# A change to a kernel

A Trainium2 kernel in Tile. Each change is traced through the code before it is run; then its result is given, and at the end why.

## The inputs

From the reference program:

~~~python
D_MODEL = 1024
BATCH = 1
SEQ = 256
DEPTH = 4
N_MIXERS = 3
N_RET = (DEPTH + 2) // 3
N_MOBA = (DEPTH + 1) // 3
N_DIFF = DEPTH // 3
RET_HEADS = 4
RET_DK = D_MODEL // RET_HEADS
RET_DV = 2 * RET_DK
RET_CHUNK = 128
ROPE_BASE = 10000.0
ATTN_HEADS = 16
HEAD_DIM = D_MODEL // ATTN_HEADS
MOBA_BLOCK = 256
MOBA_TOPK = 3
MOBA_Q_CHUNK = 16
DIFF_HEADS = ATTN_HEADS // 2
DIFF_V_DIM = 2 * HEAD_DIM
ATTN_Q_BLOCK = 128
REL_BUCKETS = 32
REL_MAX_EXACT = REL_BUCKETS // 2
REL_MAX_DISTANCE = 1024
D_FF = 4 * D_MODEL
EPS = 1e-6
NEG = -1e30
kernel_name = "hybrid_retention_moba_diffattn_trunk"
_drawn_inputs = setup_inputs
def setup_inputs(seed: int = 0) -> dict:
    key = jax.random.key(seed)
    ks = jax.random.split(key, 18)
    def nrm(k, shape, scale):
        return jax.random.normal(k, shape, jnp.float32) * scale
    D = D_MODEL
    ret_in = 2 * RET_HEADS * RET_DK + 2 * RET_HEADS * RET_DV
    return {
        "x": nrm(ks[0], (BATCH, SEQ, D), 1.0),
        "rel_bias": nrm(ks[1], (REL_BUCKETS, ATTN_HEADS), 0.5),
        "norm1": 1.0 + nrm(ks[2], (DEPTH, D), 0.02),
        "norm2": 1.0 + nrm(ks[3], (DEPTH, D), 0.02),
        "w_up": nrm(ks[4], (DEPTH, D, D_FF), D ** -0.5),
        "w_down": nrm(ks[5], (DEPTH, D_FF, D), D_FF ** -0.5),
        "ret_w_in": nrm(ks[6], (N_RET, D, ret_in), D ** -0.5),
        "ret_w_out": nrm(ks[7], (N_RET, RET_HEADS * RET_DV, D), (RET_HEADS * RET_DV) ** -0.5),
        "moba_w_in": nrm(ks[8], (N_MOBA, D, 3 * ATTN_HEADS * HEAD_DIM), D ** -0.5),
        "moba_q_norm": 1.0 + nrm(ks[9], (N_MOBA, HEAD_DIM), 0.02),
        "moba_k_norm": 1.0 + nrm(ks[10], (N_MOBA, HEAD_DIM), 0.02),
        "moba_w_out": nrm(ks[11], (N_MOBA, ATTN_HEADS * HEAD_DIM, D), (ATTN_HEADS * HEAD_DIM) ** -0.5),
        "diff_w_in": nrm(ks[12], (N_DIFF, D, 3 * ATTN_HEADS * HEAD_DIM), D ** -0.5),
        "diff_q_norm": 1.0 + nrm(ks[13], (N_DIFF, HEAD_DIM), 0.02),
        "diff_k_norm": 1.0 + nrm(ks[14], (N_DIFF, HEAD_DIM), 0.02),
        "diff_lambda": nrm(ks[15], (N_DIFF, 4, HEAD_DIM), 0.1),
        "diff_subln": 1.0 + nrm(ks[16], (N_DIFF, DIFF_V_DIM), 0.02),
        "diff_w_out": nrm(ks[17], (N_DIFF, DIFF_HEADS * DIFF_V_DIM, D), (DIFF_HEADS * DIFF_V_DIM) ** -0.5),
    }
def setup_inputs(seed=0):
    import zlib
    import numpy as np
    out = dict(_drawn_inputs(seed))
    spreads = {}
    factors = {'moba_q_norm': 8.0,
     'moba_k_norm': 8.0,
     'diff_q_norm': 8.0,
     'diff_k_norm': 8.0,
     'diff_subln': 8.0}
    for name, (base, spread) in spreads.items():
        noise = np.random.default_rng([zlib.crc32(name.encode()), seed]).standard_normal(out[name].shape)
        drawn = base * np.exp(spread * noise) if base else spread * noise
        out[name] = __import__('jax').numpy.asarray(drawn.astype(out[name].dtype))
    for name, factor in factors.items():
        out[name] = (out[name] * factor).astype(out[name].dtype)
    return out
~~~

## The kernel

This version passes the check below.

~~~python
import math
from contextlib import ExitStack
import numpy as np
import concourse.bass as bass
import concourse.tile as tile
from concourse import mybir
from concourse._compat import with_exitstack
F32 = mybir.dt.float32
F32R = mybir.dt.float32r
I32 = mybir.dt.int32
AF = mybir.ActivationFunctionType
OP = mybir.AluOpType
AX = mybir.AxisListType
P = 128
S = 256
D = 1024
DEPTH = 4
DFF = 4096
KC = D // P
RH, RDK, RDV = 4, 256, 512
AH, HD = 16, 64
NB_REL = 32
EPS = 1e-6
NEG = -1e30
GL = 384
ROWS = 96
@with_exitstack
def trunk(ctx, tc, x_in, rel_bias, norm1, norm2, w_up, w_down, ret_w_in, ret_w_out,
          moba_w_in, moba_q_norm, moba_k_norm, moba_w_out,
          diff_w_in, diff_q_norm, diff_k_norm, diff_lambda, diff_subln, diff_w_out,
          c_ident, c_rd, c_bucket, c_mask, out):
    nc = tc.nc
    PE, ACT, DVE, POOL = nc.tensor, nc.scalar, nc.vector, nc.gpsimd
    PSUM = bass.MemoryType.PSUM
    const = ctx.enter_context(tc.tile_pool(name="const", bufs=1))
    wp = ctx.enter_context(tc.tile_pool(name="wp", bufs=1))
    mp = ctx.enter_context(tc.tile_pool(name="mp", bufs=1))
    pm = ctx.enter_context(tc.tile_pool(name="pm", bufs=4, space=PSUM))
    pa = ctx.enter_context(tc.tile_pool(name="pa", bufs=4, space=PSUM))
    dram = ctx.enter_context(tc.tile_pool(name="dram", bufs=1, space=bass.MemoryType.DRAM))
    ctx.enter_context(tc.manual_schedule())
    NRAW, NPC, LA = 3, 6, 5
    def mm_bank(name):
        return pm.tile([P, 512], F32, tag="mm", name=name)
    def aux_bank(name):
        return pa.tile([P, 512], F32, tag="aux", name=name)
    pending = []
    clock = [0, 0]
    def later(n, fn, *a):
        clock[1] += 1
        pending.append((clock[0] + n, clock[1], fn, a))
    def run_due():
        while True:
            due = sorted(p for p in pending if p[0] <= clock[0])
            if not due:
                return
            p = due[0]
            pending.remove(p)
            p[2](*p[3])
    def tick():
        clock[0] += 1
        run_due()
    specs = []
    def ap2(w, off, dims):
        return bass.AP(tensor=w.tensor, offset=w.offset + off, ap=dims)
    def spec_a(w, base, pitch, c0):
        specs.append((ap2(w, base + c0, [[pitch, P], [P * pitch, 8], [1, 256]]), 8, 256))
    def spec_b(w, base, pitch, c0):
        for kh in range(2):
            specs.append((ap2(w, base + kh * 512 * pitch + c0,
                              [[pitch, P], [P * pitch, 4], [1, 512]]), 4, 512))
    def spec_o(w, base, r0):
        specs.append((ap2(w, base + r0 * D, [[D, P], [P * D, 2], [1, D]]), 2, D))
    def spec_mlp(l):
        def up(s):
            spec_a(w_up, l * D * DFF, DFF, s * 256)
        def down(s):
            spec_o(w_down, l * DFF * D, s * 256)
        up(0)
        for s in range(16):
            if s + 1 < 16:
                up(s + 1)
            down(s)
    for l in range(DEPTH):
        j = l // 3
        if l % 3 == 0:
            pitch, base = 6144, j * D * 6144
            for h in range(RH):
                spec_a(ret_w_in, base, pitch, h * 256)
                spec_a(ret_w_in, base, pitch, 1024 + h * 256)
                spec_b(ret_w_in, base, pitch, 2048 + h * 512)
                spec_b(ret_w_in, base, pitch, 4096 + h * 512)
            for s in range(8):
                spec_o(ret_w_out, j * 2048 * D, s * 256)
        else:
            wi, wo = (moba_w_in, moba_w_out) if l % 3 == 1 else (diff_w_in, diff_w_out)
            for c in (0, 1024, 512, 1536, 2048, 2560):
                spec_b(wi, j * D * 3072, 3072, c)
            for s in range(4):
                spec_o(wo, j * D * D, s * 256)
        spec_mlp(l)
    raws, pieces = {}, {}
    nxt = [0, 0, 0]
    def load_raw():
        i = nxt[0]
        if i >= len(specs):
            return
        nxt[0] += 1
        src, a, b = specs[i]
        raws[i] = wp.tile([P, a, b], F32, tag="raw", name="raw", bufs=NRAW)
        nc.sync.dma_start(raws[i], src)
    def split_piece():
        i = nxt[1]
        r = i // 2
        if r >= len(specs):
            return
        nxt[1] += 1
        _, a, b = specs[r]
        half = raws[r][:, (i % 2) * (a // 2):(i % 2 + 1) * (a // 2), :]
        hi = wp.tile([P, a // 2, b], F32R, tag="hi", name="whi", bufs=NPC)
        lo = wp.tile([P, a // 2, b], F32R, tag="lo", name="wlo", bufs=NPC)
        ACT.activation(hi, half, AF.Copy)
        DVE.tensor_tensor(lo, half, hi.bitcast(F32), op=OP.subtract)
        pieces[i] = (hi, lo)
        if i % 2 == 1:
            load_raw()
    def advance():
        while nxt[1] <= nxt[2] + LA and nxt[1] // 2 < len(specs):
            split_piece()
    def take():
        p = pieces.pop(nxt[2])
        nxt[2] += 1
        return p
    ident = const.tile([P, P], F32, name="ident")
    rows = mp.tile([HD, P], F32, tag="t2k", name="rows", bufs=4)
    X = const.tile([P, 2, D], F32, name="X")
    xf = x_in.rearrange("b s d -> (b s) d")
    ACT.dma_start(ident, c_ident)
    nc.sync.dma_start(X[:, 0, 0:512], xf[0:P, 0:512])
    ACT.dma_start(rows[0:32, :], norm1.rearrange("l (c p) -> (l c) p", p=P))
    nc.sync.dma_start(X[:, 1, 0:512], xf[P:S, 0:512])
    ACT.dma_start(rows[32:64, :], norm2.rearrange("l (c p) -> (l c) p", p=P))
    load_raw()
    for t in range(2):
        nc.sync.dma_start(X[:, t, 512:D], xf[t * P:(t + 1) * P, 512:D])
    for _ in range(1, NRAW):
        load_raw()
    rb = const.tile([NB_REL, AH], F32, name="rb")
    POOL.dma_start(rb, rel_bias)
    rows2 = mp.tile([8, P], F32, tag="t2k", name="rows2", bufs=4)
    POOL.memset(rows2, 0.0)
    for i, w in enumerate((moba_q_norm, moba_k_norm, diff_q_norm, diff_k_norm)):
        for g in range(2):
            POOL.dma_start(rows2[i:i + 1, g * HD:(g + 1) * HD], w)
    POOL.dma_start(rows2[4:5, :], diff_subln)
    W = const.tile([P, HD + 8], F32, name="W")
    wps = aux_bank("wps")
    PE.transpose(wps[:, :HD], rows, ident[:HD, :HD])
    DVE.tensor_copy(W[:, :HD], wps[:, :HD])
    qsc = const.tile([P, 4], F32, name="qsc")
    lam_init = 0.8 - 0.6 * math.exp(-0.3 * 2)
    def head_weights():
        wps2 = aux_bank("wps2")
        PE.transpose(wps2[:, :8], rows2, ident[:8, :8])
        DVE.tensor_copy(W[:, HD:HD + 8], wps2[:, :8])
        DVE.tensor_scalar(qsc[:, 0:1], W[:, 64:65], HD ** -0.5, None, op0=OP.mult)
        DVE.tensor_scalar(qsc[:, 1:2], W[:, 66:67], HD ** -0.5, None, op0=OP.mult)
        DVE.tensor_scalar(qsc[:, 2:3], W[:, 68:69], 1.0 - lam_init, None, op0=OP.mult)
    def wn(l, which, k):
        c = 32 * which + l * KC + k
        return W[:, c:c + 1]
    def small(name, shape):
        return mp.tile(shape, F32, tag="sm_" + name, name=name, bufs=3)
    def rsqrt(y, v, name):
        t = small(name + "_t", list(v.shape))
        DVE.tensor_scalar(y.bitcast(I32), v.bitcast(I32), -0.5, 1597463007.0, op0=OP.mult, op1=OP.add)
        for _ in range(3):
            DVE.tensor_tensor(t, y, y, op=OP.mult)
            DVE.scalar_tensor_tensor(t, t, -0.5, v, op0=OP.mult, op1=OP.mult)
            DVE.scalar_tensor_tensor(y, t, 1.5, y, op0=OP.add, op1=OP.mult)
    junk = const.tile([P, D], mybir.dt.bfloat16, name="junk")
    st = {}
    def norm_new():
        st["hi"] = mp.tile([P, KC, S], F32R, tag="xhi", name="xhi")
        st["lo"] = mp.tile([P, KC, S], F32R, tag="xlo", name="xlo")
    def norm_quarter(l, which, c, t):
        tt = slice(t * P, (t + 1) * P)
        for pair in range(2):
            ps = aux_bank("xt")
            for i in range(2):
                k = c * 4 + pair * 2 + i
                PE.transpose(ps[:, i * P:(i + 1) * P], X[:, t, k * P:(k + 1) * P], ident)
            for i in range(2):
                k = c * 4 + pair * 2 + i
                ACT.activation(st["hi"][:, k, tt], ps[:, i * P:(i + 1) * P], AF.Copy, scale=wn(l, which, k))
            for i in range(2):
                k = c * 4 + pair * 2 + i
                DVE.scalar_tensor_tensor(st["lo"][:, k, tt], ps[:, i * P:(i + 1) * P], wn(l, which, k),
                                         st["hi"][:, k, tt].bitcast(F32), op0=OP.mult, op1=OP.subtract)
    def rms(which):
        ss = small("ss", [P, 2])
        for t in range(2):
            ACT.activation(junk, X[:, t, :], AF.Square, accum_out=ss[:, t:t + 1])
        me = small("me", [P, 2])
        DVE.tensor_scalar(me, ss, 1.0 / D, EPS, op0=OP.mult, op1=OP.add)
        st["me"] = me
        r2 = small("r2", [P, 2])
        DVE.reciprocal(r2, me)
        st["r2"] = r2
        if which == 0:
            r = small("r", [P, 2])
            rsqrt(r, me, "r")
            st["r"] = r
    def passes(ps, ah, al, bh, bl, first, last):
        PE.matmul(ps, lhsT=ah, rhs=bh, start=first, stop=False, skip_group_check=True)
        PE.matmul(ps, lhsT=ah, rhs=bl, start=False, stop=False, skip_group_check=True)
        PE.matmul(ps, lhsT=al, rhs=bh, start=False, stop=last, skip_group_check=True)
    def mm_a(ps, half, first_of_phase=False):
        advance()
        hi, lo = take()
        for m in range(2):
            for kk in range(4):
                k = half * 4 + kk
                passes(ps[:, m * S:(m + 1) * S], hi[:, kk, m * P:(m + 1) * P], lo[:, kk, m * P:(m + 1) * P],
                       st["hi"][:, k, :], st["lo"][:, k, :],
                       half == 0 and m == 0 and kk == 0, half == 1 and m == 1 and kk == 3)
                if first_of_phase and m == 0 and kk == 1:
                    tick()
        tick()
    def mm_b(pst, q, first_of_phase=False):
        advance()
        hi, lo = take()
        for kk in range(2):
            k = q * 2 + kk
            for t in range(2):
                tt = slice(t * P, (t + 1) * P)
                passes(pst[t], st["hi"][:, k, tt], st["lo"][:, k, tt], hi[:, kk, :], lo[:, kk, :],
                       q == 0 and kk == 0, q == 3 and kk == 1)
            if first_of_phase and kk == 0:
                tick()
    QUARTERS = ((0, 0), (0, 1), (1, 0), (1, 1))
    def acc_new():
        st["acc"] = {q: mm_bank("acc") for q in QUARTERS}
    def mm_o(q, piece, src, first, last):
        c, t = q
        hi, lo = piece
        uh, ul = src
        tt = slice(t * P, (t + 1) * P)
        cc = slice(c * 512, (c + 1) * 512)
        passes(st["acc"][q], uh[:, tt], ul[:, tt], hi[:, 0, cc], lo[:, 0, cc], first, last)
    def out_piece(src, first):
        advance()
        pc = take()
        for q in QUARTERS:
            mm_o(q, pc, src, first, False)
        tick()
    def finish(srcs, r2, nxt_norm):
        pcs = [take() for _ in srcs]
        if nxt_norm is not None:
            norm_new()
        for q in QUARTERS:
            for i, (pc, src) in enumerate(zip(pcs, srcs)):
                mm_o(q, pc, src, False, i == len(srcs) - 1)
            c, t = q
            xs = X[:, t, c * 512:(c + 1) * 512]
            ps = st["acc"][q]
            if r2 is None:
                DVE.tensor_tensor(xs, ps, xs, op=OP.add)
            else:
                DVE.scalar_tensor_tensor(xs, ps, r2[:, t:t + 1], xs, op0=OP.mult, op1=OP.add)
            if nxt_norm is None:
                nc.sync.dma_start(out.rearrange("b s d -> (b s) d")[t * P:(t + 1) * P, c * 512:(c + 1) * 512], xs)
            else:
                later(1, norm_quarter, nxt_norm[0], nxt_norm[1], c, t)
            if q != QUARTERS[-1]:
                tick()
        if nxt_norm is not None:
            later(4, rms, nxt_norm[1])
    def mlp(l):
        U = {}
        def act_u(s, ps):
            u = mp.tile([P, 512], F32, tag="t2k", name="u", bufs=4)
            ACT.activation(u, ps, AF.Relu)
            DVE.scalar_tensor_tensor(u, ps, 0.0, u, op0=OP.max, op1=OP.mult)
            uu = mp.tile([P, 4, S], F32R, tag="p4k", name="uu", bufs=6)
            uh, ul = uu[:, 0:2, :], uu[:, 2:4, :]
            uf = u.rearrange("p (m s) -> p m s", m=2)
            ACT.activation(uh, uf, AF.Copy)
            DVE.tensor_tensor(ul, uf, uh.bitcast(F32), op=OP.subtract)
            U[s] = [(uh[:, m, :], ul[:, m, :]) for m in range(2)]
        def up(s):
            ps = aux_bank("up")
            mm_a(ps, 0, s == 0)
            mm_a(ps, 1)
            act_u(s, ps)
        up(0)
        acc = False
        for s in range(16):
            if s + 1 < 16:
                up(s + 1)
            if not acc:
                acc_new()
                acc = True
            if s < 14:
                for m in range(2):
                    out_piece(U[s][m], s == 0 and m == 0)
                del U[s]
            elif s == 14:
                out_piece(U[s][0], False)
            else:
                finish([U[14][1]] + U[15], st["r2"], (l + 1, 0) if l + 1 < DEPTH else None)
    def retention(l):
        OT = {}
        kd = mp.tile([P, 8, S], F32, tag="kd", name="kd")
        ACT.dma_start(kd[:, 0:6, :], c_rd.rearrange("a p s -> p a s"))
        cos_b = kd[:, 0:1, :].to_broadcast([P, 2, S])
        sin_b = kd[:, 1:2, :].to_broadcast([P, 2, S])
        def rotary(ps, dst):
            v = ps.rearrange("p (m s) -> p m s", m=2)
            a = mp.tile([P, 2, S], F32, tag="t2k", name="ra", bufs=4)
            b = mp.tile([P, 2, S], F32, tag="t2k", name="rb_", bufs=4)
            DVE.tensor_tensor(a, v, cos_b, op=OP.mult)
            DVE.tensor_tensor(b, v, sin_b, op=OP.mult)
            DVE.tensor_tensor(dst[:, 0, :], a[:, 0, :], b[:, 1, :], op=OP.subtract)
            DVE.tensor_tensor(dst[:, 1, :], b[:, 0, :], a[:, 1, :], op=OP.add)
        def scores(h, e):
            ps = aux_bank("s")
            qk = e["qk"]
            for jt, (o, n) in enumerate(((0, S), (P, P))):
                c0 = jt * S
                for c in range(2):
                    PE.matmul(ps[:, c0:c0 + n], lhsT=qk[:, 2 + c, jt * P:(jt + 1) * P],
                              rhs=qk[:, c, o:S], start=c == 0, stop=c == 1)
            s = mp.tile([P, GL], F32, tag="pe", name="s", bufs=9)
            for jt, n in ((0, S), (1, P)):
                c0 = jt * S
                DVE.scalar_tensor_tensor(s[:, c0:c0 + n], ps[:, c0:c0 + n], st["r2"][:, jt:jt + 1],
                                         kd[:, 2 + h, :n], op0=OP.mult, op1=OP.mult)
            e["s"] = s
        def av(h, e):
            s, v = e["s"], e["v"]
            o = [aux_bank("o") for _ in range(2)]
            PE.matmul(o[0], lhsT=s[:, 0:P], rhs=v[:, 0, :], start=True, stop=True)
            PE.matmul(o[1], lhsT=s[:, P:S], rhs=v[:, 0, :], start=True, stop=False)
            PE.matmul(o[1], lhsT=s[:, S:GL], rhs=v[:, 1, :], start=False, stop=True)
            so = small("so", [P, 2])
            for t in range(2):
                ACT.activation(junk[:, :512], o[t], AF.Square, accum_out=so[:, t:t + 1])
            m = small("om", [P, 2])
            DVE.tensor_tensor(m, so, st["r2"], op=OP.mult)
            DVE.tensor_scalar(m, m, 1.0 / RDV, EPS, op0=OP.mult, op1=OP.add)
            f = small("of", [P, 2])
            rsqrt(f, m, "of")
            DVE.tensor_tensor(f, f, st["r"], op=OP.mult)
            e["o"], e["f"] = o, f
        def gate(h, e, pst):
            g = mp.tile([P, 2, 512], F32, tag="p4k", name="g", bufs=6)
            for t in range(2):
                r = st["r"][:, t:t + 1]
                ACT.activation(g[:, t, :], pst[t], AF.Sigmoid, scale=r)
                DVE.scalar_tensor_tensor(g[:, t, :], pst[t], r, g[:, t, :], op0=OP.mult, op1=OP.mult)
            e["g"] = g
        def gated(h, e, t):
            go = mp.tile([P, 512], F32, tag="t2k", name="go", bufs=4)
            DVE.scalar_tensor_tensor(go, e["o"][t], e["f"][:, t:t + 1], e["g"][:, t, :],
                                     op0=OP.mult, op1=OP.mult)
            e["go", t] = go
        def to_feat(h, e, t):
            if h not in OT:
                OT[h] = (mp.tile([P, 4, S], F32R, tag="ot%d" % h, name="oh"),
                         mp.tile([P, 4, S], F32R, tag="ol%d" % h, name="ol"))
            ps = aux_bank("oT")
            for i in range(4):
                PE.transpose(ps[:, i * P:(i + 1) * P], e["go", t][:, i * P:(i + 1) * P], ident)
            v = ps.rearrange("p (i s) -> p i s", i=4)
            hi = OT[h][0][:, :, t * P:(t + 1) * P]
            lo = OT[h][1][:, :, t * P:(t + 1) * P]
            ACT.activation(hi, v, AF.Copy)
            DVE.tensor_tensor(lo, v, hi.bitcast(F32), op=OP.subtract)
        for h in range(RH):
            e = {}
            qk = mp.tile([P, 4, S], F32, tag="p4k", name="qk", bufs=6)
            e["qk"] = qk
            for w in range(2):
                ps = aux_bank("qk")
                mm_a(ps, 0, h == 0 and w == 0)
                mm_a(ps, 1)
                rotary(ps, qk[:, 2 * w:2 * w + 2, :])
            later(2, scores, h, e)
            for w in range(2):
                pst = [mm_bank("vg") for _ in range(2)]
                for q in range(4):
                    mm_b(pst, q)
                    tick()
                if w == 0:
                    v = mp.tile([P, 2, 512], F32, tag="p4k", name="v", bufs=6)
                    for t in range(2):
                        ACT.activation(v[:, t, :], pst[t], AF.Copy)
                    e["v"] = v
                    later(1, av, h, e)
                else:
                    gate(h, e, pst)
                    for t in range(2):
                        gated(h, e, t)
                        later(2, to_feat, h, e, t)
        acc_new()
        for c in range(13):
            h, i = divmod(c, 4)
            out_piece((OT[h][0][:, i, :], OT[h][1][:, i, :]), c == 0)
        finish([(OT[3][0][:, i, :], OT[3][1][:, i, :]) for i in (1, 2, 3)], None, (l, 1))
    BT = {}
    def build_bias():
        g = dram.tile([AH, GL], F32, name="gd")
        bk = mp.tile([NB_REL, GL], F32, tag="pe", name="bk", bufs=9)
        POOL.dma_start(bk, c_bucket)
        msk = mp.tile([AH, GL], F32, tag="pe", name="msk", bufs=9)
        POOL.dma_start(msk, bass.AP(tensor=c_mask.tensor, offset=c_mask.offset, ap=[[0, AH], [1, GL]]))
        ps = aux_bank("gps")
        PE.matmul(ps[:AH, :GL], lhsT=rb, rhs=bk, start=True, stop=True)
        gs = mp.tile([AH, GL], F32, tag="pe", name="gs", bufs=9)
        DVE.tensor_tensor(gs, ps[:AH, :GL], msk, op=OP.add)
        POOL.dma_start(g, gs)
        for b in range(4):
            BT[b] = mp.tile([P, 4, S], F32, tag="ot%d" % b if b < 2 else "ol%d" % (b - 2), name="bt")
            POOL.dma_start(BT[b], bass.AP(tensor=g.tensor, offset=g.offset + b * 4 * GL,
                                          ap=[[1, P], [GL, 4], [1, S]]))
    def lambda_full():
        lam = mp.tile([P, 4, HD], F32, tag="pe", name="lam", bufs=9)
        POOL.dma_start(lam, bass.AP(tensor=diff_lambda.tensor, offset=diff_lambda.offset,
                                    ap=[[0, P], [HD, 4], [1, HD]]))
        d = small("ld", [P, 2])
        for i in range(2):
            DVE.scalar_tensor_tensor(junk[:, :HD], lam[:, 2 * i, :], 1.0, lam[:, 2 * i + 1, :],
                                     op0=OP.mult, op1=OP.mult, accum_out=d[:, i:i + 1])
        ACT.activation(d, d, AF.Exp)
        nl = const.tile([P, 1], F32, name="nl")
        DVE.tensor_tensor(nl, d[:, 1:2], d[:, 0:1], op=OP.subtract)
        DVE.tensor_scalar(nl, nl, -lam_init, None, op0=OP.add)
        st["nl"] = nl
    def attention(l):
        diff = l % 3 == 2
        if not BT:
            build_bias()
        QT = [mp.tile([P, 4, S], F32, tag="p4k", name="qT", bufs=6) for _ in range(2)]
        KZ = {}
        if "kz" not in st:
            st["kz"] = mp.tile([P, 4, 2, S], F32, tag="kd", name="kz")
            POOL.memset(st["kz"][0:HD, :, 1, :], 0.0)
            POOL.memset(st["kz"][HD:P, :, 0, :], 0.0)
        KZ[0] = KZ[1] = st["kz"]
        t0 = clock[0]
        def at(tk, fn, *a):
            later(max(t0 + 1 + tk - clock[0], 0), fn, *a)
        V = [mp.tile([P, D], F32, tag="p4k", name="vt", bufs=6) for _ in range(2)]
        OT = [(mp.tile([P, 4, S], F32R, tag="ot%d" % (2 + b), name="oh"),
               mp.tile([P, 4, S], F32R, tag="ol%d" % (2 + b), name="ol")) for b in range(2)]
        if diff:
            lambda_full()
        qs = qsc[:, 1:2] if diff else qsc[:, 0:1]
        ks = W[:, 67:68] if diff else W[:, 65:66]
        PT, SM = {}, {}
        SM0, AV0 = (13, 20), (20, 24)
        def qk_norm(b, isk, pst):
            ss = small("qss", [P, 2, 8])
            m = small("qm", [P, 2, 8])
            em = small("qem", [P, 2])
            DVE.tensor_scalar(em, st["me"], EPS, None, op0=OP.mult)
            for t in range(2):
                sq = mp.tile([P, 512], F32, tag="t2k", name="sq", bufs=4)
                ACT.activation(sq, pst[t], AF.Square)
                DVE.tensor_reduce(ss[:, t, :], sq.rearrange("p (h d) -> p h d", d=HD), axis=AX.X, op=OP.add)
            for t in range(2):
                DVE.tensor_scalar(m[:, t, :], ss[:, t, :], 1.0 / HD, em[:, t:t + 1], op0=OP.mult, op1=OP.add)
            f = small("qf", [P, 2, 8])
            rsqrt(f, m, "qf")
            qn = []
            for t in range(2):
                o = mp.tile([P, 512], F32, tag="t2k", name="qn", bufs=4)
                DVE.tensor_tensor(o.rearrange("p (h d) -> p h d", d=HD),
                                  pst[t].rearrange("p (h d) -> p h d", d=HD),
                                  f[:, t, :].unsqueeze(2).to_broadcast([P, 8, HD]), op=OP.mult)
                qn.append(o)
            later(3, qk_t, b, isk, qn)
        def qk_t(b, isk, qn):
            for t in range(2):
                ps = aux_bank("qkT")
                for i in range(4):
                    PE.transpose(ps[:, i * P:(i + 1) * P], qn[t][:, i * P:(i + 1) * P], ident)
                v = ps.rearrange("p (i s) -> p i s", i=4)
                tt = slice(t * P, (t + 1) * P)
                if isk:
                    ACT.activation(KZ[b][0:HD, :, 0, tt], v[0:HD], AF.Copy, scale=ks[0:HD])
                    DVE.tensor_scalar(KZ[b][HD:P, :, 1, tt], v[HD:P], ks[HD:P], None, op0=OP.mult)
                else:
                    ACT.activation(QT[b][:, :, tt], v, AF.Copy, scale=qs)
            if isk:
                for i in range(4):
                    at(SM0[b] + i, softmax, b, i)
        def softmax(b, i):
            p = b * 4 + i
            nm = small("nm", [P, 2, 2])
            sm = mp.tile([P, 2, 2], F32, tag="smx", name="sm", bufs=12)
            ee = mp.tile([P, 2 * GL], F32, tag="pe", name="e", bufs=9)
            E = [ee[:, 0:S].rearrange("p (h k) -> p h k", h=2), ee[:, S:].rearrange("p (h k) -> p h k", h=2)]
            for qt in range(2):
                n = (qt + 1) * P
                ps = aux_bank("sc").rearrange("p (h k) -> p h k", h=2)
                PE.matmul(ps[:, :, :n], lhsT=QT[b][:, i, qt * P:(qt + 1) * P], rhs=KZ[b][:, i, :, :n],
                          start=True, stop=True)
                e = E[qt]
                for hh in range(2):
                    h = 2 * p + hh
                    DVE.tensor_tensor_reduce(e[:, hh, :], ps[:, hh, :n], BT[h // 4][:, h % 4, n - 1::-1],
                                             -1.0, 3e38, OP.add, OP.min, accum_out=nm[:, qt, hh:hh + 1])
                    ACT.activation(e[:, hh, :], e[:, hh, :], AF.Exp, bias=nm[:, qt, hh:hh + 1], scale=-1.0,
                                   accum_out=sm[:, qt, hh:hh + 1])
            SM[p] = sm
            later(1, probs, p, E, sm)
        def probs(p, E, sm):
            rs = small("rs", [P, 2, 2])
            DVE.reciprocal(rs, sm)
            if diff:
                c = small("dc", [P, 2])
                DVE.scalar_tensor_tensor(c, sm[:, :, 0], st["nl"], rs[:, :, 1], op0=OP.mult, op1=OP.mult)
                for qt in range(2):
                    DVE.scalar_tensor_tensor(E[qt][:, 0, :], E[qt][:, 1, :], c[:, qt:qt + 1], E[qt][:, 0, :],
                                             op0=OP.mult, op1=OP.add)
            else:
                for qt in range(2):
                    for hh in range(2):
                        DVE.tensor_scalar(E[qt][:, hh, :], E[qt][:, hh, :], rs[:, qt, hh:hh + 1], None, op0=OP.mult)
            later(1, probs_t, p, E)
        def probs_t(p, E):
            PT[p] = []
            pp = mp.tile([P, 2, GL], F32, tag="pe", name="pT", bufs=9)
            for hh in range(1 if diff else 2):
                ps = aux_bank("pT")
                PE.transpose(ps[:, 0:P], E[0][:, hh, :], ident)
                PE.transpose(ps[:, P:S], E[1][:, hh, 0:P], ident)
                PE.transpose(ps[:, S:GL], E[1][:, hh, P:S], ident)
                s = pp[:, hh, :]
                if hh == 0:
                    ACT.activation(s, ps[:, :GL], AF.Copy)
                else:
                    DVE.tensor_copy(s, ps[:, :GL])
                PT[p].append(s)
            at(AV0[p // 4] + p % 4, av_diff if diff else av_moba, p)
        def av_moba(p):
            ps = aux_bank("oT")
            for kt in range(2):
                for hh in range(2):
                    c0 = (2 * p + hh) * HD
                    PE.matmul(ps[hh * HD:(hh + 1) * HD, kt * P:S], lhsT=V[kt][:, c0:c0 + HD],
                              rhs=PT[p][hh][:, kt * S:kt * P + S], start=kt == 0, stop=kt == 1,
                              skip_group_check=True)
            b, i = divmod(p, 4)
            hi, lo = OT[b][0][:, i, :], OT[b][1][:, i, :]
            ACT.activation(hi, ps[:, :S], AF.Copy)
            DVE.tensor_tensor(lo, ps[:, :S], hi.bitcast(F32), op=OP.subtract)
        def av_diff(p):
            ps = aux_bank("od")
            s = PT[p][0]
            vs = slice(p * P, (p + 1) * P)
            PE.matmul(ps[:, 0:P], lhsT=s[:, 0:P], rhs=V[0][:, vs], start=True, stop=True)
            PE.matmul(ps[:, P:S], lhsT=s[:, P:S], rhs=V[0][:, vs], start=True, stop=False)
            PE.matmul(ps[:, P:S], lhsT=s[:, S:GL], rhs=V[1][:, vs], start=False, stop=True)
            so = small("so", [P, 2])
            for qt in range(2):
                ACT.activation(junk[:, :P], ps[:, qt * P:(qt + 1) * P], AF.Square, accum_out=so[:, qt:qt + 1])
            s1 = SM[p][:, :, 0]
            m = small("om", [P, 2])
            DVE.scalar_tensor_tensor(m, s1, EPS, s1, op0=OP.mult, op1=OP.mult)
            DVE.scalar_tensor_tensor(m, so, 1.0 / P, m, op0=OP.mult, op1=OP.add)
            f = small("of", [P, 2])
            rsqrt(f, m, "of")
            on = mp.tile([P, 2, P], F32, tag="on", name="on", bufs=2)
            for qt in range(2):
                DVE.tensor_scalar(on[:, qt, :], ps[:, qt * P:(qt + 1) * P], f[:, qt:qt + 1], None, op0=OP.mult)
            later(2, od_t, p, on)
        def od_t(p, on):
            ps = aux_bank("oT")
            for qt in range(2):
                PE.transpose(ps[:, qt * P:(qt + 1) * P], on[:, qt, :], ident)
            b, i = divmod(p, 4)
            hi, lo = OT[b][0][:, i, :], OT[b][1][:, i, :]
            ACT.activation(hi, ps[:, :S], AF.Copy, scale=qsc[:, 2:3])
            DVE.scalar_tensor_tensor(lo, ps[:, :S], qsc[:, 2:3], hi.bitcast(F32), op0=OP.mult, op1=OP.subtract)
        for idx, (kind, b) in enumerate(((0, 0), (1, 0), (0, 1), (1, 1), (2, 0), (2, 1))):
            pst = [mm_bank("qkv") for _ in range(2)]
            for q in range(4):
                mm_b(pst, q, idx == 0 and q == 0)
                if q < 3:
                    tick()
            if kind < 2:
                qk_norm(b, kind, pst)
            else:
                for t in range(2):
                    ACT.activation(V[t][:, b * 512:(b + 1) * 512], pst[t], AF.Copy, scale=st["r"][:, t:t + 1])
            tick()
        acc_new()
        srcs = [(OT[c // 4][0][:, c % 4, :], OT[c // 4][1][:, c % 4, :]) for c in range(8)]
        for c in range(5):
            out_piece(srcs[c], c == 0)
        finish(srcs[5:], None, (l, 1))
    norm_new()
    for c in range(2):
        for t in range(2):
            norm_quarter(0, 0, c, t)
    later(3, rms, 0)
    later(10, head_weights)
    for l in range(DEPTH):
        if l % 3 == 0:
            retention(l)
        else:
            attention(l)
        mlp(l)
    assert not pending and not pieces, (pending, pieces)
_INS = ["x", "rel_bias", "norm1", "norm2", "w_up", "w_down", "ret_w_in", "ret_w_out",
        "moba_w_in", "moba_q_norm", "moba_k_norm", "moba_w_out",
        "diff_w_in", "diff_q_norm", "diff_k_norm", "diff_lambda", "diff_subln", "diff_w_out"]
def _consts():
    f = np.float32
    ident = np.eye(P, dtype=f)
    inv = f(10000.0) ** (-np.arange(0, RDK, 2, dtype=f) / f(RDK))
    ang = (np.arange(S, dtype=f)[None, :] * inv[:, None]).astype(f)
    rot = np.stack([np.cos(ang), np.sin(ang)]).astype(f)
    rel = np.arange(S)[None, :] - np.arange(P)[:, None]
    lg = np.log(f(1.0) - f(2.0) ** (f(-5.0) - np.arange(RH, dtype=f))).astype(np.float64)
    decay = np.where(rel[None] >= 0, np.exp(np.maximum(rel, 0)[None] * lg[:, None, None]), 0.0) * RDK ** -0.5
    dist = np.arange(GL) - 127
    n = np.maximum(dist, 0)
    nf = np.maximum(n, 1).astype(f)
    large = 16 + (np.log(nf / f(16)) / f(math.log(64.0)) * f(16)).astype(np.int32)
    bkt = np.where(n < 16, n, np.minimum(large, NB_REL - 1))
    onehot = ((np.arange(NB_REL)[:, None] == bkt[None]) & (dist >= 0)[None]).astype(f)
    mask = np.where(dist >= 0, 0.0, NEG).astype(f)[None]
    return {"c_ident": ident, "c_rd": np.concatenate([rot, decay.astype(f)]), "c_bucket": onehot, "c_mask": mask}
def kernel(**inputs):
    import concourse.bacc as _bacc
    from concourse.bass_utils import run_bass_kernel_spmd as _run
    nc = _bacc.Bacc("TRN2", target_bir_lowering=False, num_devices=1)
    arrays, args = {}, []
    given = [(n, inputs[n]) for n in _INS] + list(_consts().items())
    for name, a in given:
        a = np.ascontiguousarray(a)
        arrays[f"in_{name}_dram"] = a
        args.append(nc.dram_tensor(f"in_{name}_dram", a.shape, mybir.dt.from_np(a.dtype), kind="ExternalInput").ap())
    args.append(nc.dram_tensor("out_0_dram", (1, S, D), F32, kind="ExternalOutput").ap())
    with tile.TileContext(nc) as tc:
        trunk(tc, *args)
    r = _run(nc, [arrays], core_ids=[0])
    return r.results[0]["out_0_dram"]
~~~

## The check

Each version is built for the chip and then run in the instruction-level simulator with its race detector on. The run must end, and the outputs must be finite and agree with the reference within bounds. A version can fail by a data race, a semaphore race, a deadlock, NaN or inf, wrong values, a read of memory that it has not written, or a refusal by the build. The simulator fills memory that was never written with NaN and refuses most reads of bytes that still belong to an earlier tile. Tile gives a tile its slot at its first write; tiles of one tag take their slots in the order in which the code first writes them, while other ready work may be reordered; a deadlock over slots is found when the kernel is built.

## Change 1, to the kernel above

~~~diff
--- before.py
+++ after.py
@@ -171,13 +171,18 @@
         return W[:, c:c + 1]
     def small(name, shape):
         return mp.tile(shape, F32, tag="sm_" + name, name=name, bufs=3)
-    def rsqrt(y, v, name):
+    def rsqrt(y, v, name, eng):
         t = small(name + "_t", list(v.shape))
-        DVE.tensor_scalar(y.bitcast(I32), v.bitcast(I32), -0.5, 1597463007.0, op0=OP.mult, op1=OP.add)
+        eng.tensor_scalar(y.bitcast(I32), v.bitcast(I32), -0.5, 1597463007.0, op0=OP.mult, op1=OP.add)
         for _ in range(3):
-            DVE.tensor_tensor(t, y, y, op=OP.mult)
-            DVE.scalar_tensor_tensor(t, t, -0.5, v, op0=OP.mult, op1=OP.mult)
-            DVE.scalar_tensor_tensor(y, t, 1.5, y, op0=OP.add, op1=OP.mult)
+            eng.tensor_tensor(t, y, y, op=OP.mult)
+            if eng is DVE:
+                eng.scalar_tensor_tensor(t, t, -0.5, v, op0=OP.mult, op1=OP.mult)
+                eng.scalar_tensor_tensor(y, t, 1.5, y, op0=OP.add, op1=OP.mult)
+            else:
+                eng.tensor_tensor(t, t, v, op=OP.mult)
+                eng.tensor_scalar(t, t, -0.5, 1.5, op0=OP.mult, op1=OP.add)
+                eng.tensor_tensor(y, t, y, op=OP.mult)
     junk = const.tile([P, D], mybir.dt.bfloat16, name="junk")
     st = {}
     def norm_new():
@@ -202,21 +207,22 @@
         for t in range(2):
             ACT.activation(junk, X[:, t, :], AF.Square, accum_out=ss[:, t:t + 1])
         me = small("me", [P, 2])
-        DVE.tensor_scalar(me, ss, 1.0 / D, EPS, op0=OP.mult, op1=OP.add)
+        POOL.tensor_scalar(me, ss, 1.0 / D, EPS, op0=OP.mult, op1=OP.add)
         st["me"] = me
         r2 = small("r2", [P, 2])
         DVE.reciprocal(r2, me)
         st["r2"] = r2
         if which == 0:
             r = small("r", [P, 2])
-            rsqrt(r, me, "r")
+            rsqrt(r, me, "r", POOL)
             st["r"] = r
     def passes(ps, ah, al, bh, bl, first, last):
         PE.matmul(ps, lhsT=ah, rhs=bh, start=first, stop=False, skip_group_check=True)
         PE.matmul(ps, lhsT=ah, rhs=bl, start=False, stop=False, skip_group_check=True)
         PE.matmul(ps, lhsT=al, rhs=bh, start=False, stop=last, skip_group_check=True)
     def mm_a(ps, half, first_of_phase=False):
-        advance()
+        if not first_of_phase:
+            advance()
         hi, lo = take()
         for m in range(2):
             for kk in range(4):
@@ -228,7 +234,8 @@
                     tick()
         tick()
     def mm_b(pst, q, first_of_phase=False):
-        advance()
+        if not first_of_phase:
+            advance()
         hi, lo = take()
         for kk in range(2):
             k = q * 2 + kk
@@ -271,11 +278,10 @@
             if nxt_norm is None:
                 nc.sync.dma_start(out.rearrange("b s d -> (b s) d")[t * P:(t + 1) * P, c * 512:(c + 1) * 512], xs)
             else:
-                later(1, norm_quarter, nxt_norm[0], nxt_norm[1], c, t)
-            if q != QUARTERS[-1]:
-                tick()
+                later(2, norm_quarter, nxt_norm[0], nxt_norm[1], c, t)
+            tick()
         if nxt_norm is not None:
-            later(4, rms, nxt_norm[1])
+            later(3, rms, nxt_norm[1])
     def mlp(l):
         U = {}
         def act_u(s, ps):
@@ -347,11 +353,11 @@
             for t in range(2):
                 ACT.activation(junk[:, :512], o[t], AF.Square, accum_out=so[:, t:t + 1])
             m = small("om", [P, 2])
-            DVE.tensor_tensor(m, so, st["r2"], op=OP.mult)
-            DVE.tensor_scalar(m, m, 1.0 / RDV, EPS, op0=OP.mult, op1=OP.add)
+            POOL.tensor_tensor(m, so, st["r2"], op=OP.mult)
+            POOL.tensor_scalar(m, m, 1.0 / RDV, EPS, op0=OP.mult, op1=OP.add)
             f = small("of", [P, 2])
-            rsqrt(f, m, "of")
-            DVE.tensor_tensor(f, f, st["r"], op=OP.mult)
+            rsqrt(f, m, "of", POOL)
+            POOL.tensor_tensor(f, f, st["r"], op=OP.mult)
             e["o"], e["f"] = o, f
         def gate(h, e, pst):
             g = mp.tile([P, 2, 512], F32, tag="p4k", name="g", bufs=6)
@@ -464,15 +470,17 @@
             ss = small("qss", [P, 2, 8])
             m = small("qm", [P, 2, 8])
             em = small("qem", [P, 2])
-            DVE.tensor_scalar(em, st["me"], EPS, None, op0=OP.mult)
+            POOL.tensor_scalar(em, st["me"], EPS, None, op0=OP.mult)
             for t in range(2):
                 sq = mp.tile([P, 512], F32, tag="t2k", name="sq", bufs=4)
                 ACT.activation(sq, pst[t], AF.Square)
                 DVE.tensor_reduce(ss[:, t, :], sq.rearrange("p (h d) -> p h d", d=HD), axis=AX.X, op=OP.add)
             for t in range(2):
                 DVE.tensor_scalar(m[:, t, :], ss[:, t, :], 1.0 / HD, em[:, t:t + 1], op0=OP.mult, op1=OP.add)
+            later(0 if isk else 1, qk_scale, b, isk, pst, m)
+        def qk_scale(b, isk, pst, m):
             f = small("qf", [P, 2, 8])
-            rsqrt(f, m, "qf")
+            rsqrt(f, m, "qf", DVE if isk else POOL)
             qn = []
             for t in range(2):
                 o = mp.tile([P, 512], F32, tag="t2k", name="qn", bufs=4)
@@ -480,7 +488,7 @@
                                   pst[t].rearrange("p (h d) -> p h d", d=HD),
                                   f[:, t, :].unsqueeze(2).to_broadcast([P, 8, HD]), op=OP.mult)
                 qn.append(o)
-            later(3, qk_t, b, isk, qn)
+            later(3 if isk else 4, qk_t, b, isk, qn)
         def qk_t(b, isk, qn):
             for t in range(2):
                 ps = aux_bank("qkT")
@@ -529,7 +537,7 @@
                 for qt in range(2):
                     for hh in range(2):
                         DVE.tensor_scalar(E[qt][:, hh, :], E[qt][:, hh, :], rs[:, qt, hh:hh + 1], None, op0=OP.mult)
-            later(1, probs_t, p, E)
+            later(2, probs_t, p, E)
         def probs_t(p, E):
             PT[p] = []
             pp = mp.tile([P, 2, GL], F32, tag="pe", name="pT", bufs=9)
@@ -544,7 +552,10 @@
                 else:
                     DVE.tensor_copy(s, ps[:, :GL])
                 PT[p].append(s)
-            at(AV0[p // 4] + p % 4, av_diff if diff else av_moba, p)
+            if not diff:
+                at(AV0[p // 4] + p % 4, av_moba, p)
+            elif p % 4 == 3:
+                at(AV0[p // 4], av_diff, p // 4)
         def av_moba(p):
             ps = aux_bank("oT")
             for kt in range(2):
@@ -557,26 +568,37 @@
             hi, lo = OT[b][0][:, i, :], OT[b][1][:, i, :]
             ACT.activation(hi, ps[:, :S], AF.Copy)
             DVE.tensor_tensor(lo, ps[:, :S], hi.bitcast(F32), op=OP.subtract)
-        def av_diff(p):
-            ps = aux_bank("od")
-            s = PT[p][0]
-            vs = slice(p * P, (p + 1) * P)
-            PE.matmul(ps[:, 0:P], lhsT=s[:, 0:P], rhs=V[0][:, vs], start=True, stop=True)
-            PE.matmul(ps[:, P:S], lhsT=s[:, P:S], rhs=V[0][:, vs], start=True, stop=False)
-            PE.matmul(ps[:, P:S], lhsT=s[:, S:GL], rhs=V[1][:, vs], start=False, stop=True)
-            so = small("so", [P, 2])
-            for qt in range(2):
-                ACT.activation(junk[:, :P], ps[:, qt * P:(qt + 1) * P], AF.Square, accum_out=so[:, qt:qt + 1])
-            s1 = SM[p][:, :, 0]
-            m = small("om", [P, 2])
-            DVE.scalar_tensor_tensor(m, s1, EPS, s1, op0=OP.mult, op1=OP.mult)
-            DVE.scalar_tensor_tensor(m, so, 1.0 / P, m, op0=OP.mult, op1=OP.add)
-            f = small("of", [P, 2])
-            rsqrt(f, m, "of")
-            on = mp.tile([P, 2, P], F32, tag="on", name="on", bufs=2)
-            for qt in range(2):
-                DVE.tensor_scalar(on[:, qt, :], ps[:, qt * P:(qt + 1) * P], f[:, qt:qt + 1], None, op0=OP.mult)
-            later(2, od_t, p, on)
+        def av_diff(b):
+            so = small("so", [P, 4, 2])
+            sums = small("s1", [P, 4, 2])
+            banks = []
+            for i in range(4):
+                p = b * 4 + i
+                if i % 2 == 0:
+                    banks.append(aux_bank("od").rearrange("p (i q v) -> p i q v", i=2, q=2))
+                ps = banks[-1][:, i % 2]
+                s = PT[p][0]
+                vs = slice(p * P, (p + 1) * P)
+                PE.matmul(ps[:, 0], lhsT=s[:, 0:P], rhs=V[0][:, vs], start=True, stop=True)
+                PE.matmul(ps[:, 1], lhsT=s[:, P:S], rhs=V[0][:, vs], start=True, stop=False)
+                PE.matmul(ps[:, 1], lhsT=s[:, S:GL], rhs=V[1][:, vs], start=False, stop=True)
+                for qt in range(2):
+                    ACT.activation(junk[:, :P], ps[:, qt], AF.Square, accum_out=so[:, i, qt:qt + 1])
+                POOL.tensor_copy(sums[:, i, :], SM[p][:, :, 0])
+            m = small("om", [P, 4, 2])
+            POOL.tensor_tensor(m, sums, sums, op=OP.mult)
+            POOL.tensor_scalar(m, m, EPS, None, op0=OP.mult)
+            POOL.tensor_scalar(so, so, 1.0 / P, None, op0=OP.mult)
+            POOL.tensor_tensor(m, m, so, op=OP.add)
+            f = small("of", [P, 4, 2])
+            rsqrt(f, m, "of", POOL)
+            later(2, od_scale, b, banks, f)
+        def od_scale(b, banks, f):
+            for i in range(4):
+                on = mp.tile([P, 2, P], F32, tag="on", name="on", bufs=4)
+                for qt in range(2):
+                    DVE.tensor_scalar(on[:, qt, :], banks[i // 2][:, i % 2, qt], f[:, i, qt:qt + 1], None, op0=OP.mult)
+                later(1 + i // 2, od_t, b * 4 + i, on)
         def od_t(p, on):
             ps = aux_bank("oT")
             for qt in range(2):
@@ -606,6 +628,7 @@
     for c in range(2):
         for t in range(2):
             norm_quarter(0, 0, c, t)
+        split_piece()
     later(3, rms, 0)
     later(10, head_weights)
     for l in range(DEPTH):
~~~

### Trace

1. The diff in order.
- `rsqrt` gains `eng`, with a branch without `scalar_tensor_tensor` for POOL; it touches small SBUF tiles.
- `rms` puts `me` and the layer-norm `rsqrt` on POOL.
- `mm_a`, `mm_b`: no `advance()` when `first_of_phase`; this touches tags "hi" and "lo" (6 slots each).
- `finish`: quarters deferred by 2, a tick after every quarter, `rms` by 3.
- `av` (retention): the statistics move to POOL.
- `qk_norm` is cut into `qk_norm` and `qk_scale`; `qk_t` moves to 3 or 4 ticks later; tag "t2k" (4 slots).
- `probs_t` is deferred by 2 instead of 1; tag "pe" (9 slots).
- `av_diff` works on four heads at once, then `od_scale`, then `od_t`; aux banks, "on" with 4 slots, tags "sm_so", "sm_s1", "sm_om", "sm_of".
- Start-up: a `split_piece()` after each norm half.

2. POOL operands. `me`, `ss`, `so`, `m`, `f`, `st["r2"]`, `SM[p]` are all `mp` tiles, hence SBUF; none is PSUM, which the Trainium skill's GPSIMD page forbids that engine. The branch computes y·(1.5 − 0.5·y²·v), the same step as on DVE. The seed multiplies and adds through fp32, the ordinary elementwise path that page describes. Each core stays on its own partitions, so no cross-core read arises. Nothing fails here.

3. Can `take()` pop a piece not yet split? At start pieces 0 and 1 exist, and the first `mm_a` takes 0. The next `advance()` has `nxt[2]` = 1 and splits 2..6; piece 6 reuses the slot of piece 0, whose matmuls are already written. At a boundary, the last `out_piece` taking n has split up to n+5; `finish` takes n+1..n+3; the unadvanced call takes n+4, which exists. The next `advance()` reaches n+10, reusing n+4's slot after its matmuls. Closed by LA = 5.

4. Is a norm quarter still written before its reader? With clock T at the entry of `finish`, dues are T+2, T+3, T+4, T+5. Ticks within `finish` reach T+4, so (0,0), (0,1), (1,0) run. The first `mm_a` half reads k 0..3; its inner tick, T+5, runs (1,1) before half 1. In `mm_b`, q = 2 is the first to read k = 4, also after the inner tick. `rms` is due T+7, ahead of the first `qk_norm`. All four quarters precede their readers.

5. `qk_scale` order. Let R = clock − t0 − 1 in `attention`; the inner tick of the first `mm_b` gives R = 0, and group idx ends with the tick to R = 4·idx+4. Group 0: `qk_norm` at R = 3, `qk_scale` at 4, `qk_t` due 8. Group 1: `qk_norm` at R = 7, `qk_scale` due 7, run in the tick to 8, sorted ahead of `qk_t` of group 0. So "t2k" gets two new `qn` while the old two await their transposes. Does this lock? The new DVE writes wait for PE transposes whose inputs are already written, into aux banks whose readers precede. Those transposes do not need the new `qn`. No cycle is visible in the lines, though it leans on other ready work passing the blocked write.

6. `mm` banks: `qk_scale` of each group runs at that group's final tick, before the next group's matmuls, so the readers of `pst` are written before the bank pair returns two groups later. Closed.

7. Softmax chain for moba, last half: `SM0[1]` = 20, so `softmax` runs at R = 20..23, `probs` at 21..24, `probs_t` at 23..26. `av_moba` is due at 24 + i, so p = 4..7 run at R = 24..27. The output phase: six groups end at R = 24; `out_piece` c is emitted at R = 24 + c and its tick gives 25 + c. So p = 4 is read at 28, after 24; `finish` reads p = 5..7 from 29 on, after 27. The moba layer holds.

8. "pe" slots: order e0..e3, pT0..pT3, e4 makes nine; e5 at R = 21 needs e0, freed by `probs_t` at 16. No shortage.

9. The same chain for diff (layer 2). `elif p % 4 == 3: at(AV0[p // 4], av_diff, p // 4)` is met when p = 7 reaches `probs_t`, at R = 23 + 1 + 2 = 26. `at(24)` is past, so its delay is `max(..., 0)` = 0 and `av_diff(1)` runs at R = 26. It queues `later(2, od_scale, ...)`, R = 28. That queues `later(1 + i // 2, od_t, ...)`: p = 4, 5 at R = 29, p = 6, 7 at R = 30.

10. When are those outputs read? `for c in range(5): out_piece(srcs[c], c == 0)`: c = 4 is emitted at R = 28, after the tick that ran `od_scale` and before its own tick to 29. `srcs[4]` is `OT[1][0][:, 0, :]` and `OT[1][1][:, 0, :]`, whose only writer in this layer is `od_t(4, ...)` at R = 29. So the matmul reading `OT[1]` stands in the code before any write of that tile.

11. `finish(srcs[5:], ...)` begins at R = 29. p = 5 is there, but the first quarter's matmuls for p = 6 and 7 come before the tick to 30, again ahead of their `od_t`.

12. Could the count be one off? In the old code: `softmax` 20 + i, `probs_t` 22 + i, `av_diff` 24 + i, `od_t` 26 + i, so p = 7 at R = 29, in the final tick of `out_piece` 4, just before `finish` reads it. The old schedule fits exactly; the new one is later by 3 ticks for p = 4 and by 1 for p = 7, while the first half (`av_diff(0)` at 20, `od_t` at 23 and 24) is in time for c = 0..3 from R = 24.

13. What does the early read meet? Tile follows dependencies in the order written, so the later `od_t` becomes a write after a read and nothing makes the read wait. `OT` is created afresh in each `attention` call, on tags "ot3" and "ol3", which held layer 1's tile. The new tile has no written bytes when c = 4 reads it: either stale bytes of the earlier tile or no slot at all.

14. Weighing. POOL legality, the piece lookahead, norm order and moba timing close. The "t2k" inversion is possible trouble only. The read of `OT[1]` before its `od_t` in the diff layer is fixed by program order on every schedule. The forecast is a read of memory not written, or still another tile's.

Verdict before the run: it reads memory that it has not written, or goes out of bounds (chance of passing: 4 in 100).

### Result

The version read memory that it had not written, or went out of bounds.

~~~text
RuntimeError: Attempt to read data for sbuf tensor oh_6346 (id: 835) accessed memory that's potentially conflicting with
  - oh_3551 (line 461, id: 467)
~~~

## Trying a fix

Steps 9 to 11 found this: oh_6346 is very likely layer 2's OT[1][0], read ahead of od_t, and oh_3551, line 461, the earlier tile on those bytes. The repair must make od_t for p = 4 due by R = 28 and for p = 7 by R = 29, hence one tick less before od_scale.

~~~diff
--- before.py
+++ after.py
@@ -593,5 +593,5 @@
             f = small("of", [P, 4, 2])
             rsqrt(f, m, "of", POOL)
-            later(2, od_scale, b, banks, f)
+            later(1, od_scale, b, banks, f)
         def od_scale(b, banks, f):
             for i in range(4):
~~~

Now av_diff(1) at R = 26 gives od_scale at 27, od_t for p = 4, 5 at 28 in the tick of out_piece 3, and for p = 6, 7 at 29 in the tick of out_piece 4, before finish. The first half moves to 21, 22 and 23, still before R = 24, and the two od banks are released earlier. The pe order is unchanged. The margin is zero ticks, but program order is fixed. Wrong values from the POOL seed, hidden until now, remain the main risk. Chance of passing: 88 in 100.

The patched version passed the check.

The run confirms that the diff layer's reads now find written bytes; the patched version was not run on a chip. The patch cures the fault by program order and leaves every unit of the change in place. It gives up one of the two ticks that POOL's statistics had before `od_scale`, in both halves. The values also came out within bounds, so the POOL seed risk did not show. Still to mend: `max(..., 0)` in `at` hides that `AV0[1]` = 24 is missed.

## Why change 1 failed

The rule: a read traced before the first write of its tile is ordered after no write, so it meets whatever the slot held. This comes from the message and the code. Before the change, `od_t` for p = 7 ran at R = 29, in the last tick before `finish` reads it; nothing but that tick count protected these lines.

By the code, a chip would multiply stale data too (not run).

The trace in hindsight. Steps 9 to 11 decided it and recount exactly, as does step 12's comparison with the old code.

Step 5 left a doubt. Its statement that the new `qn` writes wait for the transposes is not shown by the code: the last reads of the k group's two `sq` tiles are already written, so two slots can come free without the transposes, unless slots are handed out in fixed rotation. The patched version keeps that order and passes, so it locks neither at the build nor in the simulator. Step 13's choice, "either stale bytes of the earlier tile or no slot at all", is settled by the message as the earlier tile's bytes.

To carry over. When a change batches or delays a producer in a hand-timed schedule, recount the tick of the last producer against the tick at which each consumer is emitted. A `max(..., 0)` on a missed deadline runs the work late and does not hold the reader back.
